# A change to a kernel

A Trainium2 kernel in raw Bass. Each change is traced through the code before it is run; then its result is given, and at the end why.

## The inputs

From the reference program:

~~~python
D_MODEL = 1024
BATCH = 1
SEQ = 256
DEPTH = 2
NORM_EPS = 1e-6
D_FF = 256 * ((8 * D_MODEL // 3 + 255) // 256)
CHUNK = 64
MIX_W = D_MODEL
M_DH = 64
M_W = MIX_W // 4
M_HEADS = M_W // M_DH
R_DH = 64
R_W = MIX_W // 4
R_HEADS = R_W // R_DH
ROPE_BASE = 10000.0
G_DH = 128
G_W = MIX_W - M_W - R_W
G_HEADS = G_W // G_DH
CONV_K = 4
IN_SIZES = (M_W, M_W, M_W, M_W, M_HEADS, M_HEADS,
            R_W, R_W, R_W, R_W,
            G_W, G_W, G_W, G_W, G_HEADS, G_HEADS)
IN_W = sum(IN_SIZES)
D_MIX = D_MODEL
GLA_HEADS = 4
GLA_WIDTH = D_MIX // 2
GLA_DV = GLA_WIDTH // GLA_HEADS
GLA_DK = GLA_DV // 2
GLA_GATE_RANK = 16
GLA_GATE_NORMALIZER = 16.0
SGU_WIDTH = D_MIX - GLA_WIDTH
SGU_GROUPS = 4
SGU_GROUP_DIM = SGU_WIDTH // SGU_GROUPS
SGU_WINDOW = 128
COL_Q = GLA_HEADS * GLA_DK
COL_K = GLA_HEADS * GLA_DK
COL_V = GLA_WIDTH
COL_R = GLA_WIDTH
COL_A = GLA_GATE_RANK
COL_SU = SGU_WIDTH
COL_SV = SGU_WIDTH
PEER_HEADS = 8
PEER_NKEYS = 128
PEER_TOPK = 16
PEER_DQ = 256
def setup_inputs(seed=0):
    out = dict(first_inputs(seed))
    for name, value in second_inputs(seed + 1).items():
        if name != "x":
            out[name + "_2"] = value
    return out
def setup_inputs(seed=0):
    import zlib
    import numpy as np
    out = dict(_drawn_inputs(seed))
    spreads = {}
    factors = {'m_i_bias': 64.0,
     'm_out_norm': 4.452,
     'r_out_norm': 4.469,
     'g_out_norm': 3.413,
     'ffn2_norm': 3.595,
     'b_gate_2': 4.482,
     'gla_norm_g_2': 7.229,
     'sgu_ln_g_2': 7.656,
     'sgu_ln_b_2': 18.335,
     'sgu_b_2': 17.37}
    for name, (base, spread) in spreads.items():
        noise = np.random.default_rng([zlib.crc32(name.encode()), seed]).standard_normal(out[name].shape)
        drawn = base * np.exp(spread * noise) if base else spread * noise
        out[name] = __import__('jax').numpy.asarray(drawn.astype(out[name].dtype))
    for name, factor in factors.items():
        out[name] = (out[name] * factor).astype(out[name].dtype)
    return out
~~~

## The kernel

This version passes the check below. Parts that the changes do not touch are left out, as marked.

~~~python
from contextlib import ExitStack
import numpy as np
import concourse.bass as bass
from concourse import mybir
F32 = mybir.dt.float32
U32 = mybir.dt.uint32
F32R = mybir.dt.float32r
F16 = mybir.dt.float16
ALU = mybir.AluOpType
ACT = mybir.ActivationFunctionType
AX_X = mybir.AxisListType.X
P = 128
D = 1024
T = 256
NB = T // P
DC = D // P
DEPTH = 2
D_FF = 2816
FT = D_FF // P
SBUF_BASE = 16512
RING = 3
SPLIT = 3
NKEYS = 128
TOPK = 16
PH = 8
HK = PH * TOPK
# ... lines 27 to 31 left out
UNITS_BODY = 12
U_FIRST = 92
POOL_LOWS = 18
EXP_AT = (19, 39, 76)
ZEROED = 16
# ... lines 37 to 43 stand in the diff
C_RET, C_COS, C_SIN, C_N1 = 0, 1024, 1088, 1152
P_FFN1, P_MIX, P_FFN2, P_Y, P_CONV = 0, 8, 16, 24, 32
# ... lines 46 to 50 left out
Q_TOK = Q_K1 + 256
Q_N = Q_TOK + 1
# ... lines 53 to 78 left out
    for part, stages in parts:
# ... lines 80 to 86 left out
def build_program(nc, x, stream, consts, consts1, levels, p1, p2, swt, wa, wgu, rows1, rows2, rows3, out):
    ctx = ExitStack()
    with ctx:
        def sem(name):
            return ctx.enter_context(nc.semaphore(name))
# ... lines 92 to 100 stand in the diff
        wsp = at("wsp", place, [P, SPLIT, 2, 1024], F32R)
        place += 4 * SPLIT * 2048
# ... lines 103 to 121 stand in the diff
        topi = at("topi", place + 1024, [P, 2 * PH, TOPK], U32)
        posi = at("posi", place + 3072, [P, PH, TOPK], U32)
# ... lines 124 to 127 left out
        pr2 = at("pr2", place, [P, DEPTH, Q_N])
        place += -(-4 * DEPTH * Q_N // 32) * 32
        st = at("st", place, [P, 32])
        moments = st[:, 24:28].rearrange("p (b s) -> p b s", b=NB)
        gmx = at("gmx", place + 128, [P, PH])
# ... lines 133 to 136 left out
        back = (back0, back1, back23[:, 0, :], back23[:, 1, :])
        assert SBUF_BASE + place + 1248 + 1024 <= nc.sbuf_usable_end and SBUF_BASE >= nc.sbuf_base
        W = [ctx.enter_context(nc.psum_tensor(f"work{i}", [P, 512], F32)) for i in range(4)]
        ACC = [ctx.enter_context(nc.psum_tensor(f"acc{i}", [P, 512], F32)) for i in range(4)]
        ident = cst[:, C_ID:C_ID + 128]
# ... lines 142 to 144 left out
        used = [0]
# ... lines 146 to 232 left out
        used[0] = mark
# ... lines 234 to 249 left out
        sq2 = area(512)
# ... lines 251 to 258 stand in the diff
        slot_loaded = [sem(f"slot_loaded{i}") for i in range(RING)]
        unit_done = sem("unit_done")
# ... lines 261 to 274 left out
        h_back = sem("h_back")
# ... lines 276 to 281 stand in the diff
        zeroed = sem("zeroed")
        scattered = sem("scattered")
        oh_equal = sem("oh_equal")
# ... lines 285 to 291 stand in the diff
        high_done = sem("high_done")
# ... lines 293 to 296 left out
        act_low = sem("act_low")
# ... lines 298 to 301 left out
        def ev(name):
            if name not in named:
                named[name] = sem(name)
            return named[name]
# ... lines 306 to 309 left out
        class Group:
            def __init__(self, part, name):
                self.k, self.j, self.u = BASE[part, name]
            def bank(self, q):
                return W[(self.k + q) % 4]
            def claim(self, pe, q, it=0):
                n = (self.k + q) // 4
                if n > 0:
                    pe.wait_ge(bank_free[(self.k + q) % 4], n + it)
            def ready(self, eng, q):
                eng.wait_ge(job_done, self.j + q + 1)
            def ready_unit(self, eng, i, it=0):
                eng.wait_ge(unit_done, self.u + i + 1 + it)
            def free(self, ins, q):
                ins.then_inc(bank_free[(self.k + q) % 4], 1)
            def freed(self, eng, q, it=0):
                eng.wait_ge(bank_free[(self.k + q) % 4], (self.k + q) // 4 + 1 + it)
            def unit(self, pe, i, it=0):
                n = self.u + i
                pe.wait_ge(low_done, n + 1 + it)
                return wsp[:, n % SPLIT, :, :]
        class Pairs(Group):
            def bank(self, c):
                return W[(self.k + c // 2) % 4][:, T * (c % 2):T * (c % 2) + T]
            def both(self, c):
                return W[(self.k + c // 2) % 4][:, :]
            def free(self, ins, c, n=1):
# ... lines 337 to 344 stand in the diff
            def __call__(self, ins):
# ... lines 346 to 348 left out
        class Splitter:
            def __init__(self, eng, high):
                self.eng, self.high, self.next = eng, high, 0
            def one(self, n, it=0, body=6):
                src, dst = ring[:, n % RING, :], wsp[:, n % SPLIT, :, :]
                if self.high:
                    self.eng.wait_ge(slot_loaded[n % RING], 16 * (n // RING + 1) + (16 * body // RING) * it)
                    if n >= SPLIT:
                        self.eng.wait_ge(unit_done, n - SPLIT + 1 + body * it)
                    self.eng.activation(dst[:, 0, :], src, ACT.Copy).then_inc(high_done, 1)
                else:
                    self.eng.wait_ge(high_done, n + 1 + body * it)
                    self.eng.tensor_tensor(dst[:, 1, :], src, dst[:, 0, :].bitcast(F32), ALU.subtract)\
                        .then_inc(low_done, 1)
            def upto(self, n):
                while self.next <= min(n, UNITS - 1):
                    self.one(self.next)
                    self.next += 1
# ... lines 367 to 381 left out
        def _(sp):
            sp.dma_start(h[:, 0, :], x[0:P, :]).then_inc(x_in[0], 16)
            sp.dma_start(h[:, 1, :], x[P:T, :]).then_inc(x_in[1], 16)
            sp.dma_start(cst[:, :], consts).then_inc(first_in, 16)
            sp.dma_start(pr1[:, :, :], p1.rearrange("l p n -> p l n")).then_inc(first_in, 16)
            for n in range(RING):
                sp.dma_start(ring[:, n, :], stream[n]).then_inc(slot_loaded[n], 16)
            def load(n, it=0, body=0):
                sp.wait_ge(low_done, n - RING + 1 + body * it)
                sp.dma_start(ring[:, n % RING, :], stream[bass.ds(it * body + n, 1)].rearrange("a p n -> p (a n)"))\
                  .then_inc(slot_loaded[n % RING], 16)
            def loads(a, b):
                rounds = (b - a) // RING
                if rounds > 1:
# ... lines 396 to 398 left out
                    a += RING * rounds
                for n in range(a, min(b, UNITS)):
# ... lines 401 to 415 stand in the diff
                U, U2, V = (Group(f"peer{l}", name) for name in ("U", "U2", "V"))
# ... lines 417 to 423 left out
                for q in range(full * UNITS_BODY, NKEYS - 2):
                    load(U.u + ahead + q)
                    if q < U_FIRST:
                        act_out(U, l, q, q)
# ... lines 428 to 434 stand in the diff
                for q in range(NKEYS - 2, NKEYS):
                    act_out(U2, l, q, q - U_FIRST)
                sp.wait_ge(unit_done, V.u)
                second_back(l, 2)
                second_back(l, 3)
# ... lines 440 to 446 stand in the diff
                with sp.Fori(0, full) as it:
                    for q in range(UNITS_BODY):
# ... lines 449 to 455 left out
            for b in range(NB):
                sp.wait_ge(ev("out_ready"), b + 1)
                sp.dma_start(out[P * b:P * b + P, :], h[:, b, :]).then_inc(stored, 16)
            sp.wait_ge(stored, 16 * NB)
        served = [0]
        def serve(pool, a, times=1):
            for _ in range(times):
                served[0] += 1
                pool.wait_ge(ev("square_ready"), served[0])
                pool.tensor_tensor(a, a, mhalf.broadcast_to(a.shape), ALU.pow).then_inc(ev("rsqrt_ready"), 1)
# ... lines 466 to 486 left out
        def _(pool):
            def load_rows(a, b):
                pool.dma_start(rows[:, 0:a.shape[0]], a.partition_broadcast(P)).then_inc(rows_in, 16)
                pool.dma_start(rows[:, 1024:1024 + b.shape[0]], b.partition_broadcast(P)).then_inc(rows_in, 16)
# ... lines 491 to 512 left out
            for l in range(DEPTH):
# ... lines 514 to 538 left out
                pool.dma_start(saved, h).then_inc(h_saved, 16)
                pool.wait_ge(h_saved, 16 * (l + 1))
                U = Group(f"peer{l}", "U")
                first = U.u + 3
                pool.wait_ge(low_done, first)
                with pool.Fori(0, POOL_LOWS // RING) as it:
                    for n in range(first, first + RING):
                        pool.wait_ge(high_done, n + 1 + RING * it)
# ... lines 547 to 553 stand in the diff
                        pool.wait_ge(scattered, ROUND * (PH * l + i))
                    for n in range(TOPK * i, TOPK * i + TOPK):
# ... lines 556 to 568 stand in the diff
        def _(pe):
            PARTS = ((0, 0), (0, 1), (1, 0))
            def busy_bank(G, q, n):
                G.claim(pe, q)
                for _ in range(n):
                    pe.matmul(G.bank(q)[:, :], lhsT=xsp[:, 0, 6, 0:128],
                              rhs=xcs[:, 4, :, :].rearrange("p s t -> p (s t)"), start=True, stop=True)
            def product_unit(G, i, out_, it=0, x=None):
                w = G.unit(pe, i, it)
                for c in range(DC):
                    if x is not None:
# ... lines 580 to 583 left out
                mm.then_inc(unit_done, 1)
            def wide_unit(G, i, out_, it=0, x=None):
# ... lines 586 to 593 left out
                mm.then_inc(unit_done, 1)
            def norm_xT(part, src, first, second, busy, between=None):
                G = Pairs(part, "xT")
                for q in range(4):
                    G.claim(pe, q)
                for _ in range(busy):
                    pe.matmul(G.both(6), lhsT=xsp[:, 0, 6, 0:128], rhs=xcs[:, 4, :, :].rearrange("p s t -> p (s t)"),
                              start=True, stop=True)
                for c in range(DC):
                    if c == 0:
                        pe.wait_ge(ev(first[0]), first[1])
                    elif c == DC // 2 and first[0] == "xs_ready":
                        pe.wait_ge(ev(first[0]), first[1] + 1)
                    pe.transpose(G.bank(c)[:, 0:128], src[:, 0, 128 * c:128 * c + 128], ident)
                if between is not None:
                    acc_claim(pe, between)
                    for _ in range(6):
                        pe.matmul(ACC[0][:, :], lhsT=xsp[:, 0, 6, 0:128],
                                  rhs=xcs[:, 4, :, :].rearrange("p s t -> p (s t)"), start=True, stop=True)
                for c in range(DC):
                    if c == 0:
                        pe.wait_ge(ev(second[0]), second[1])
                    elif c == DC // 2 and second[0] == "xs_ready":
# ... lines 617 to 632 left out
            def down_unit(G, i, act, first, last, it=0):
                w = G.unit(pe, i, it)
                for b in range(NB):
                    order = [(m, n) for n in range(2) for m in range(3)] if last else [(m, n) for m in range(3) for n in range(2)]
                    for m, n in order:
                        pa, pw = PARTS[m]
                        mm = pe.matmul(ACC[2 * b + n][:, :], lhsT=act[:, pa, 128 * b:128 * b + 128],
                                       rhs=w[:, pw, 512 * n:512 * n + 512],
                                       start=(first and m == 0), stop=(last and m == 2))
                        if last and m == 2 and n == 0:
                            mm.then_inc(ev("half_block"), 1)
                    if last and b == 0:
                        mm.then_inc(ev("first_block"), 1)
                mm.then_inc(unit_done, 1)
# ... lines 647 to 1087 left out
            def peer(part, l):
# ... lines 1089 to 1119 left out
                pe.wait_ge(ev("sel_ready"), 3 * (l + 1))
# ... lines 1121 to 1124 left out
                U2 = Group(part, "U2")
                for q in range(U_FIRST, NKEYS):
                    U2.claim(pe, q - U_FIRST)
                    product_unit(U2, q - U_FIRST, U2.bank(q - U_FIRST)[:, 0:T])
                    for g in range(groups_behind(q - 1), groups_behind(q)):
# ... lines 1130 to 1133 left out
                        slot = oh[:, g % OH_SLOTS]
# ... lines 1135 to 1138 left out
                        mm.then_inc(g_done, 1)
                G = Group(part, "V")
                pe.wait_ge(g_moved, GROUPS * (l + 1))
# ... lines 1142 to 1148 stand in the diff
                    for q in range(6):
# ... lines 1150 to 1155 stand in the diff
                mix1(f"mix1{l}", l)
                ffn(f"ffn2{l}", 3 * l + 3, (2 * l + 1) * FT)
# ... lines 1158 to 1161 left out
        def _(act):
            step = Chain(act, act_step)
            split = Splitter(act, True)
            def xsp_highs(part, name, gain, first=0, n=DC, dst=xsp):
                G = Group(part, name)
                for q in range(n):
                    c = first + q
                    G.ready(act, q)
                    act.activation(dst[:, 0, c, :], G.bank(q)[:, 0:T], ACT.Copy,
                                   scale=1.0 if gain is None else gain[:, c:c + 1]).then_inc(xsp_high, 1)
# ... lines 1172 to 1218 left out
                def gate(t, it=0):
                    G.freed(act, 2 * t, it)
                    if tiles + t >= 2:
                        act.wait_ge(prod_done, tiles + t - 1 + 2 * it)
                    act.activation(sil[:, t % 2, :], gsum[:, t % 2, :], ACT.Silu).then_inc(silu_done, 1)
# ... lines 1224 to 1481 left out
            def peer(part, l):
# ... lines 1483 to 1491 left out
                for q in range(4):
                    G.ready(act, q)
                    G.free(act.activation(sc1[:, 512 * q:512 * q + 512], G.bank(q)[:, :], ACT.Copy), q)
                G, U2 = Group(part, "U"), Group(part, "U2")
# ... lines 1496 to 1510 stand in the diff
                exponentials(0, selv[:, 0, 2, 0:HK // 2])
# ... lines 1512 to 1514 left out
                exponentials(2, selv[:, 1, 2, :])
                activate_all(EXP_AT[2], U_FIRST)
# ... lines 1517 to 1554 stand in the diff
            for l in range(DEPTH):
                ffn(f"ffn1{l}", l, P_FFN1, f"ffn2{l - 1}" if l else None, 2 * l * FT)
# ... lines 1557 to 1564 left out
        def _(dve):
            step = Chain(dve, dve_step)
            ts, tt, stt = dve.tensor_scalar, dve.tensor_tensor, dve.scalar_tensor_tensor
# ... lines 1568 to 1605 left out
            def rms(part, gain):
                rms_scale()
                for b in range(NB):
                    scaled()
                    for n in range(2):
                        s = slice(512 * n, 512 * n + 512)
                        ts(xs[:, b, s], h[:, b, s], st[:, 2 + b:3 + b], None, ALU.mult).then_inc(ev("xs_ready"), 1)
# ... lines 1613 to 1620 left out
                    dve.wait_ge(first_in, 32)
# ... lines 1622 to 1634 stand in the diff
                    hs = h[:, b, 512 * n:512 * n + 512]
# ... lines 1636 to 1643 left out
            def add_to_h(part, last, scale_acc, scale_h):
                add_block(0, last, scale_acc, scale_h)
                add_block(1, last, scale_acc, scale_h)
                h_added(dve, part)
            def ffn(part, l, gain, tiles):
# ... lines 1649 to 1665 left out
                def low(t, it=0):
                    dve.wait_ge(prod_done, tiles + t + 1 + 2 * it)
                    dve.wait_ge(act_high, tiles + t + 1 + 2 * it)
                    tt(hsp[:, t % 2, 1, :], prod[:, t % 2, :], hsp[:, t % 2, 0, :].bitcast(F32), ALU.subtract)\
                        .then_inc(act_low, 1)
# ... lines 1671 to 1686 left out
                gate_sum(FT - 1)
                split.upto(G.u + 3 * FT - 1)
# ... lines 1689 to 1695 stand in the diff
                    summed[0] += 1
                    dve.wait_ge(ev("head_sums"), summed[0])
                    ts(ss[:, b, :], ss[:, b, :], 1.0 / d, eps, ALU.mult, ALU.add).then_inc(ev("square_ready"), 1)
# ... lines 1699 to 1707 left out
            def mix1(part, l):
# ... lines 1709 to 1953 left out
                for b in range(NB):
                    summed[0] += 1
                    dve.wait_ge(ev("head_sums"), summed[0])
                    ts(ssq[:, b, :], ssq[:, b, :], 1.0 / 128, EPS1, ALU.mult, ALU.add).then_inc(ev("square_ready"), 1)
# ... lines 1958 to 1967 left out
                ins.then_inc(ev("y_ready"), 1)
# ... lines 1969 to 1975 stand in the diff
                for b in range(NB):
# ... lines 1977 to 1991 left out
                if part is None:
                    dve.memset(st[:, 31:32], 0.0).then_inc(side_free, 1)
# ... lines 1994 to 2018 left out
            def mix2(part, l):
# ... lines 2020 to 2108 left out
                dve.memset(st[:, 31:32], 0.0).then_inc(rows_free, 1)
# ... lines 2110 to 2125 left out
                dve.memset(st[:, 30:31], 0.0).then_inc(ev("y_ready"), 1)
# ... lines 2127 to 2133 stand in the diff
                step(dve.match_replace(tmp, vals[:, 0:8], src, LOWEST))
# ... lines 2135 to 2138 left out
            def peer(part, l):
                split.upto(Group(part, "tt").u + 1)
                x_lows(part, None)
                U = Group(part, "U")
# ... lines 2143 to 2183 left out
                def less_the_first(b, first, n):
                    g3 = by_head(b, first, n)
# ... lines 2186 to 2188 left out
                def gates_of(b, first, n):
                    exps[0] += 1
                    g3 = by_head(b, first, n)
# ... lines 2192 to 2199 stand in the diff
                    step(ts(spots[:, k], selv[:, 0, 0, k], 256.0, pr2[:, l, Q_TOK:Q_TOK + 1], ALU.mult, ALU.add))
# ... lines 2201 to 2212 left out
                dve.wait_ge(low_done, split.next)
# ... lines 2214 to 2219 left out
                dve.memset(st[:, 31:32], 0.0).then_inc(acc_free, 1)
# ... lines 2221 to 2251 left out
                for m in range(2):
# ... lines 2253 to 2258 stand in the diff
                S = Group(part, "selT")
# ... lines 2260 to 2267 left out
                def one_hot(g):
                    n = GROUPS * l + g
                    if g >= OH_SLOTS:
                        dve.wait_ge(g_done, n - OH_SLOTS + 1)
                    slot = oh[:, g % OH_SLOTS]
# ... lines 2273 to 2275 left out
                def gate_parts(g):
                    n = GROUPS * l + g
                    dve.wait_ge(oh_equal, n + 1)
                    slot = oh[:, g % OH_SLOTS]
# ... lines 2280 to 2289 left out
                U2 = Group(part, "U2")
# ... lines 2291 to 2302 stand in the diff
                gate(1)
# ... lines 2304 to 2307 left out
                for q in range(NKEYS - 4, NKEYS):
# ... lines 2309 to 2320 stand in the diff
                    low(j)
# ... lines 2322 to 2328 stand in the diff
            for l in range(DEPTH):
# ... lines 2330 to 2376 left out
    first = {n: u for n, (_, _, u) in BASE.items()}
    def put(part, name, a, i=0, step=1):
# ... lines 2379 to 2399 left out
        for name, at, n in (("ttk", 0, 4), ("ttv", 4, 4), ("ttq0", 8, 2), ("ttq1", 10, 2), ("ttm0", 12, 2), ("ttm1", 14, 2)):
# ... lines 2401 to 2404 left out
        for at, name in ((P_FFN1, "ffn1_norm"), (P_MIX, "mix_norm"), (P_FFN2, "ffn2_norm")):
# ... lines 2406 to 2411 left out
        gates = np.concatenate([s[4], s[5], s[14], s[15]], 1)
# ... lines 2413 to 2433 left out
    rows2 = np.stack([np.stack([v["ln_in_g_2"], v["ln_in_b_2"]])] +
                     [np.stack([v[f"ln{n}_g_2"][l], v[f"ln{n}_b_2"][l]]) for l in range(DEPTH) for n in (1, 2)])
# ... lines 2436 to 2452 left out
~~~

## The check

Each version is built for the chip and then run in the instruction-level simulator with its race detector on. The run must end, and the outputs must be finite and agree with the reference within bounds. A version can fail by a data race, a semaphore race, a deadlock, NaN or inf, wrong values, a read of memory that it has not written, or a refusal by the build. The simulator fills memory that was never written with NaN and refuses most reads of bytes that still belong to an earlier tile. The race detector takes semaphore waits and drains, with what follows from them, as order. Queue order serves between TensorE's matmuls and transposes, except in the row-tile case below; on another engine it does not order a compute instruction's write after an earlier compute instruction's read, whatever the distance. It also counts as data races, when nothing orders them, two engines on one PSUM bank and 32-partition quadrant, reads included; two matmuls from different row tiles of one tiling mode into one bank and quadrant; and two Pool instructions in which different Q7 cores both read or both write the same 16 partitions, the cores being counted from each operand's start partition. A wait on an engine's compute instruction covers its earlier compute instructions. Most reads of SBUF or PSUM bytes last written under another tensor's name are refused, padding included.

## Change 1, to the kernel above

~~~diff
--- before.py
+++ after.py
@@ -37,7 +37,20 @@
 RESTORE_AT = 40
 OH_SLOTS = 3
 GATE_SCALE = 2.0 ** 15
-GROUPS = P // 4
+FETCHED = 64
+TD = T - FETCHED
+KEPT = TD - P
+GROUPS = KEPT // 4
+HALF_K = TOPK // 2
+ROWS = PH * HALF_K
+SLOTS = 7
+ROUNDS = ROWS // SLOTS
+BY_POOL = (1, 3, 5)
+BATCH = 16
+BATCHES = ROWS // BATCH
+SEGMENTS = ((0, 2, 1), (2, 4, 2), (4, 6, 3), (6, 9, 4))
+ROW_AT = (1, 2, 4, 6, 7, 9, 11)
+USES = [len(range(s, ROWS, SLOTS)) for s in range(SLOTS)]
 ROUND = 16 * TOPK
 C_ID, C_TRI, C_ONE, C_IOTA = 0, 128, 256, 384
 C_N = C_IOTA + 128
@@ -92,9 +105,22 @@
         def at(name, place, shape, dt=F32):
             t = nc.alloc_sbuf_tensor_at(name, shape, dt, offset=SBUF_BASE + place)
             return t[tuple(slice(0, n) for n in shape)]
-        arena = at("arena", 0, [P, NKEYS * T])
+        arena = at("arena", 0, [P, NKEYS * TD])
         ysp = at("ysp", 0, [P, 2, 4, T], F32R)
         scratch = at("scratch", 0, [P, NKEYS * T])
+        place = 4 * NKEYS * TD
+        fetched = at("fetched", place, [P, SLOTS, D])
+        place += 4 * SLOTS * D
+        acts = at("acts", place, [P, 4, P])
+        place += 16 * P
+        gidx = at("gidx", place, [P, 2, HK], U32)
+        place += 8 * HK
+        fgate = at("fgate", place, [P, HK])
+        place += 4 * HK
+        coef = at("coef", place, [P, ROWS])
+        place += 4 * ROWS
+        assert place <= 4 * NKEYS * T
+        packed = fetched[:, 0, :]
         place = 4 * NKEYS * T
         ring = at("ring", place, [P, RING, 1024])
         place += 4 * RING * 1024
@@ -103,19 +129,22 @@
         xcs = at("xsp", place, [P, DC, 2, T], F32R)
         xsp = xcs.rearrange("p c s t -> p s c t")
         back23 = at("back23", place, [P, 2, T])
+        row_total = at("row_total", place + 2048, [P, D])
+        row_total2 = at("row_total2", place + 2048 + 4 * D, [P, D])
+        fold = at("fold", place + 2048 + 8 * D, [P, 192])
         place += 16384
         h = at("h", place, [P, NB, D])
         sc1 = at("scores", place, [P, 2048])
         rows = at("rows_sb", place + 8192, [P, 2048])
         oh = at("one_hots", place, [P, OH_SLOTS, 3, 2, NKEYS, 2], F16)
         selT = at("selT", place + 8192 + 4 * 1280, [P, 4, P], F16)
-        acts = at("acts", place + 8192 + 4 * 1536, [P, 4, P])
         hits = at("hits", place + 8192 + 4 * 768, [P, 2048], F16)
         topf2 = at("topf2", place + 8192 + 4 * 1792, [P, 2 * PH, TOPK, 2], F16)
         cst = at("cst", place + 16384, [P, C_N])
         iota2 = at("iota2", place + 16384 + 4 * C_TRI, [P, NKEYS, 2], F16)
         place += 16384 + 4 * C_N
         hsp = at("hsp", place, [P, 2, 2, T], F32R)
+        gsp = at("gsp", place, [P, 2, TD, 2], F32R)
         spots = at("spots", place + 2048, [P, HK], U32)
         back1 = at("back1", place + 4096, [P, T])
         topv = at("topv", place, [P, 2 * PH, TOPK])
@@ -251,8 +280,9 @@
         ssq2 = area(NB, 4)
         bst = area(NB, 6)
         bag = area(NB, 2)
+        assert used[0] <= NKEYS * TD
         qT = arena[:, 0:16 * T].rearrange("p (a t) -> p a t", a=16)
-        gates = arena[:, :].rearrange("p (j t) -> p j t", j=NKEYS)[:, :, P:T]
+        gates = arena[:, :].rearrange("p (j t) -> p j t", j=NKEYS)[:, :, P:TD]
         selv = rows[:, 0:3 * 2 * HK].rearrange("p (b s k) -> p b s k", b=NB, s=3)
         cand = rows[:, 768:1792].rearrange("p (h n) -> p h n", h=PH // 2)
         cand2 = rows[:, 1792:2048]
@@ -276,6 +306,7 @@
         saved = nc.dram_tensor("h_saved_dram", (P, NB, D), F32, kind="Internal").ap()
         second_dram = [nc.dram_tensor(f"second_dram{l}", (NKEYS * P * T, 1), F32, kind="Internal").ap() for l in range(DEPTH)]
         second_rows = [d.rearrange("(j p t) o -> j p (t o)", j=NKEYS, p=P) for d in second_dram]
+        value_rows = stream.rearrange("n p d -> (n p) d")
         row_dram = [nc.dram_tensor(f"row_dram{l}", (4, T), F32, kind="Internal").ap() for l in range(DEPTH)]
         rows_out = sem("rows_out")
         bm_in = sem("bm_in")
@@ -285,7 +316,15 @@
         oh_ready = sem("oh_ready")
         g_done = sem("g_done")
         g_moved = sem("g_moved")
-        acts_out = sem("acts_out")
+        rows_moved = sem("rows_moved")
+        gates_moved = sem("gates_moved")
+        row_in = [sem(f"row_in{i}") for i in range(SLOTS)]
+        elem_in = [sem(f"elem_in{b}") for b in range(BATCHES)]
+        totals_clear = sem("totals_clear")
+        row_scaled = sem("row_scaled")
+        used_dve = sem("used_dve")
+        used_pool = sem("used_pool")
+        packed_out = sem("packed_out")
         acts_slot = [sem(f"acts_slot{i}") for i in range(4)]
         back_in = [sem(f"back_in{i}") for i in range(4)]
         gated = sem("gated")
@@ -337,8 +376,11 @@
                 ins.then_inc(bank_free[(self.k + c // 2) % 4], n)
             def freed(self, eng, c):
                 eng.wait_ge(bank_free[(self.k + c // 2) % 4], (self.k + c // 2) // 4 + 1 + c % 2)
-        def spills(slot):
-            return len([j for j in range(U_FIRST, NKEYS) if j % 4 == slot])
+        SPILLS = NKEYS // 4
+        def by_dve(m):
+            return len([n for n in range(m) if n % SLOTS not in BY_POOL])
+        def by_pool(m):
+            return len([n for n in range(m) if n % SLOTS in BY_POOL])
         class Chain:
             def __init__(self, eng, semaphore):
                 self.eng, self.sem, self.n = eng, semaphore, 0
@@ -401,15 +443,12 @@
                     load(n)
             def act_out(U, l, j, q, it=0):
                 U.freed(sp, q, (UNITS_BODY // 4) * it)
-                if j < U_FIRST:
-                    sp.dma_start(second_rows[l][bass.ds(it * UNITS_BODY + j, 1)][:, :, P:T].rearrange("a p t -> p (a t)"),
-                                 arena[:, bass.ds(it * (UNITS_BODY * T) + j * T + P, P)]).then_inc(acts_out, 16)
-                else:
-                    sp.dma_start(second_rows[l][j][:, P:T], acts[:, j % 4, :]).then_inc(acts_slot[j % 4], 16)
+                sp.dma_start(second_rows[l][bass.ds(it * UNITS_BODY + j, 1)][:, :, P:T].rearrange("a p t -> p (a t)"),
+                             acts[:, j % 4, :]).then_inc(acts_slot[j % 4], 16)
             def second_back(l, j, it=0):
                 if j >= 4:
                     sp.wait_ge(gated, NKEYS * l + j - 3 + it * UNITS_BODY)
-                sp.dma_start(back[j % 4], second_rows[l][bass.ds(it * UNITS_BODY + j, 1)].rearrange("a p t -> p (a t)"))\
+                sp.dma_start(back[j % 4][:, 0:TD], second_rows[l][bass.ds(it * UNITS_BODY + j, 1)][:, :, 0:TD].rearrange("a p t -> p (a t)"))\
                   .then_inc(back_in[j % 4], 16)
             at_unit = RING
             for l in range(DEPTH):
@@ -428,7 +467,8 @@
                     else:
                         act_out(U2, l, q, q - U_FIRST)
                     if q == NKEYS - 6:
-                        sp.wait_ge(acts_out, 16 * U_FIRST * (l + 1))
+                        for s in range(4):
+                            sp.wait_ge(acts_slot[s], 16 * (SPILLS * l + 1))
                         sp.wait_ge(scattered, ROUND * PH * (l + 1))
                         second_back(l, 0)
                         second_back(l, 1)
@@ -440,7 +480,7 @@
                 load(U.u + ahead + NKEYS - 2)
                 load(U.u + ahead + NKEYS - 1)
                 for s in range(4):
-                    sp.wait_ge(acts_slot[s], 16 * (l + 1) * spills(s))
+                    sp.wait_ge(acts_slot[s], 16 * SPILLS * (l + 1))
                 for j in range(4, 7):
                     second_back(l, j)
                 full = (NKEYS - 7) // UNITS_BODY
@@ -547,7 +587,33 @@
                         dst = wsp[:, n % SPLIT, :, :]
                         pool.tensor_tensor(dst[:, 1, :], ring[:, n % RING, :], dst[:, 0, :].bitcast(F32), ALU.subtract)                            .then_inc(low_done, 1)
                 pool.wait_ge(zeroed, 16 * ZEROED * (l + 1))
+                def low_halves(a):
+                    return a.rearrange("p (h k) -> p h k", h=PH)[:, :, 0:HALF_K]
+                def high_halves(a):
+                    return a.rearrange("p (h k) -> p h k", h=PH)[:, :, HALF_K:TOPK]
+                def place_of(m):
+                    return TOPK * (m // HALF_K) + m % HALF_K
+                def fetch(m):
+                    r, k = m % SLOTS, place_of(m)
+                    if m >= SLOTS:
+                        if r in BY_POOL:
+                            pool.wait_ge(used_pool, by_pool(ROWS) * l + by_pool(m - SLOTS + 1))
+                        else:
+                            pool.wait_ge(used_dve, by_dve(ROWS) * l + by_dve(m - SLOTS + 1))
+                    pool.indirect_dma_start(out=fetched[:, r, :], out_offset=None, in_=value_rows,
+                                            in_offset=bass.IndirectOffsetOnAxis(gidx[:, 0, k:k + 1], 0))\
+                        .then_inc(row_in[r], 16)
+                def fetch_act(m):
+                    k = place_of(m)
+                    pool.indirect_dma_start(out=coef[:, m:m + 1], out_offset=None, in_=second_dram[l],
+                                            in_offset=bass.IndirectOffsetOnAxis(gidx[:, 1, k:k + 1], 0))\
+                        .then_inc(elem_in[m // BATCH], 16)
                 for i in range(PH):
+                    if i == PH - 1:
+                        pool.wait_ge(ev("sel_ready"), 3 * (l + 1))
+                        for w in range(2):
+                            pool.dma_start(low_halves(gidx[0:64, w, :]), high_halves(gidx[64:P, w, :])).then_inc(rows_moved, 16)
+                        pool.dma_start(low_halves(fgate[0:64, :]), high_halves(fgate[64:P, :])).then_inc(gates_moved, 16)
                     if i % (PH // 2) == 0:
                         pool.wait_ge(ev("sel_ready"), 3 * l + i // (PH // 2) + 1)
                     if PH * l + i:
@@ -556,13 +622,41 @@
                         pool.indirect_dma_start(out=second_dram[l], in_=selv[:, 0, 2, n:n + 1], in_offset=None,
                                                 out_offset=bass.IndirectOffsetOnAxis(spots[:, n:n + 1], 0),
                                                 compute_op=ALU.add).then_inc(scattered, 16)
-                pool.wait_ge(scattered, ROUND * PH * (l + 1))
-                pool.wait_ge(g_done, GROUPS * (l + 1))
-                pool.wait_ge(gated, NKEYS * l + RESTORE_AT)
-                pool.dma_start(h, saved).then_inc(h_back, 16)
+                pool.wait_ge(rows_moved, 32 * (l + 1))
+                for m in range(SLOTS):
+                    fetch(m)
+                pool.wait_ge(unit_done, Group(f"peer{l}", "V").u)
+                pool.memset(row_total, 0.0)
+                pool.memset(row_total2, 0.0).then_inc(totals_clear, 1)
                 for s in range(4):
-                    pool.wait_ge(acts_slot[s], 16 * (l + 1) * spills(s))
-                load_rows(rows2[2 * l + 2, 0], rows2[2 * l + 2, 1])
+                    pool.wait_ge(acts_slot[s], 16 * SPILLS * (l + 1))
+                for m in range(BATCH):
+                    fetch_act(m)
+                more = BATCH
+                for t in range(ROUNDS):
+                    for r in range(SLOTS):
+                        m = SLOTS * t + r
+                        if r in BY_POOL:
+                            n = by_pool(ROWS) * l + by_pool(m)
+                            pool.wait_ge(row_scaled, n + 1)
+                            pool.wait_ge(totals_clear, l + 1)
+                            if n:
+                                pool.wait_ge(used_pool, n)
+                            pool.tensor_tensor(row_total2, row_total2, fetched[:, r, :], ALU.add).then_inc(used_pool, 1)
+                        if m + SLOTS < ROWS:
+                            fetch(m + SLOTS)
+                        while more < min(ROWS, BATCH + (4 * m + 6) // 3):
+                            fetch_act(more)
+                            more += 1
+                    if t == 3:
+                        pool.wait_ge(scattered, ROUND * PH * (l + 1))
+                        pool.wait_ge(g_done, GROUPS * (l + 1))
+                        pool.wait_ge(gated, NKEYS * l + RESTORE_AT)
+                        pool.dma_start(h, saved).then_inc(h_back, 16)
+                        load_rows(rows2[2 * l + 2, 0], rows2[2 * l + 2, 1])
+                pool.wait_ge(used_dve, by_dve(ROWS) * (l + 1))
+                pool.wait_ge(used_pool, by_pool(ROWS) * (l + 1))
+                pool.tensor_tensor(row_total, row_total, row_total2, ALU.add).then_inc(ev("rows_added"), 1)
                 serve(pool, moments[:, 0, 1:2])
                 serve(pool, moments[:, 1, 1:2])
         @block.tensor
@@ -1142,7 +1236,23 @@
                 def value_unit(i, first, last, it=None):
                     n = 0 if it is None else it
                     pe.wait_ge(act_low, n * 6 + (TILES + NKEYS * l + i + 1))
-                    down_unit(G, i, hsp[:, i % 2, :, :], first, last, 6 * n)
+                    w = G.unit(pe, i, 6 * n)
+                    both = gsp[:, i % 2, :, :].rearrange("p t s -> p (t s)")
+                    act = gsp[:, i % 2, :, :]
+                    for m in range(2):
+                        for n in range(2):
+                            mm = pe.matmul(ACC[2 + n][:, :], lhsT=both[:, 2 * P:2 * TD], rhs=w[:, m, 512 * n:512 * n + 512],
+                                           start=(first and m == 0), stop=(last and m == 1))
+                    if last:
+                        mm.then_inc(ev("packed_done"), 1)
+                    order = [(m, n) for n in range(2) for m in range(3)] if last else [(m, n) for m in range(3) for n in range(2)]
+                    for m, n in order:
+                        pa, pw = PARTS[m]
+                        mm = pe.matmul(ACC[n][:, :], lhsT=act[:, 0:P, pa], rhs=w[:, pw, 512 * n:512 * n + 512],
+                                       start=(first and m == 0), stop=(last and m == 2))
+                        if last and m == 2 and n == 0:
+                            mm.then_inc(ev("half_block"), 1)
+                    mm.then_inc(unit_done, 1)
                 value_unit(0, True, False)
                 value_unit(1, False, False)
                 with pe.Fori(0, 20) as it:
@@ -1150,6 +1260,13 @@
                         value_unit(2 + q, False, False, it)
                 for q in range(122, 128):
                     value_unit(q, False, q == 127)
+                pe.wait_ge(ev("rows_added"), l + 1)
+                for n in range(2):
+                    pe.wait_ge(packed_out, 2 * l + n + 1)
+                    c = slice(512 * n, 512 * n + 512)
+                    pe.matmul(ACC[2 + n][:, :], lhsT=fold[:, 64:192], rhs=row_total[:, c], start=True, stop=False)
+                    mm = pe.matmul(ACC[2 + n][:, :], lhsT=fold[:, 0:P], rhs=packed[:, c], start=False, stop=True)
+                    mm.then_inc(ev("first_block" if n else "half_block"), 1)
             pe.wait_ge(first_in, 32)
             for l in range(DEPTH):
                 ffn(f"ffn1{l}", 3 * l + 1, 2 * l * FT)
@@ -1496,15 +1613,21 @@
                 def activate(q, it=0):
                     split.one(G.u + q + 3, it, UNITS_BODY)
                     G.ready_unit(act, q, it * UNITS_BODY)
-                    G.free(act.activation(arena[:, bass.ds(it * (UNITS_BODY * T) + q * T, T)], G.bank(q)[:, 0:T], ACT.Gelu), q)
+                    if q >= 4:
+                        act.wait_ge(acts_slot[q % 4], 16 * (SPILLS * l + q // 4) + (4 * UNITS_BODY) * it)
+                    act.activation(arena[:, bass.ds(it * (UNITS_BODY * TD) + q * TD, P)], G.bank(q)[:, 0:P], ACT.Gelu)
+                    G.free(act.activation(acts[:, q % 4, :], G.bank(q)[:, P:T], ACT.Gelu), q)
                 def exponentials(n, g):
                     act.wait_ge(ev("smx_ready"), 3 * l + n + 1)
                     act.activation(g, g, ACT.Exp).then_inc(ev("smx_exp"), 1)
                 def activate_all(first, last):
                     rounds = (last - first) // UNITS_BODY
-                    with act.Fori(0, rounds) as it:
-                        for q in range(first, first + UNITS_BODY):
-                            activate(q, it)
+                    if rounds > 1:
+                        with act.Fori(0, rounds) as it:
+                            for q in range(first, first + UNITS_BODY):
+                                activate(q, it)
+                    else:
+                        rounds = 0
                     for q in range(first + rounds * UNITS_BODY, last):
                         activate(q)
                 activate_all(0, EXP_AT[0])
@@ -1517,38 +1640,53 @@
                 split.next = G.u + U_FIRST + 3
                 V = Group(part, "V")
                 def stage(j, it=0):
-                    act.wait_ge(gated, it * 6 + (NKEYS * l + j + 1))
+                    act.wait_ge(gated, it * 12 + (NKEYS * l + j + 1))
                     if j >= 2:
-                        V.ready_unit(act, j - 2, it * 6)
-                    act.activation(hsp[:, j % 2, 0, :], arena[:, bass.ds(it * (6 * T) + j * T, T)], ACT.Copy)\
+                        V.ready_unit(act, j - 2, it * 12)
+                    act.activation(gsp[:, j % 2, :, 0], arena[:, bass.ds(it * (12 * TD) + j * TD, TD)], ACT.Copy)\
                        .then_inc(act_high, 1)
+                def scale_row(m, it=0):
+                    r = m % SLOTS
+                    act.wait_ge(row_in[r], 16 * (USES[r] * l + m // SLOTS + 1) + 16 * it)
+                    act.activation(fetched[:, r, :], fetched[:, r, :], ACT.Copy, scale=coef[:, bass.ds(it * SLOTS + m, 1)])\
+                       .then_inc(row_scaled, 1)
                 for q in range(U_FIRST, NKEYS):
                     i = q - U_FIRST
                     split.upto(G.u + q + 3)
                     U2.ready_unit(act, i)
-                    if i >= 4:
-                        act.wait_ge(acts_slot[q % 4], 16 * (spills(q % 4) * l + i // 4))
-                    act.activation(arena[:, q * T:q * T + P], U2.bank(i)[:, 0:P], ACT.Gelu)
+                    act.wait_ge(acts_slot[q % 4], 16 * (SPILLS * l + q // 4))
+                    act.activation(arena[:, q * TD:q * TD + P], U2.bank(i)[:, 0:P], ACT.Gelu)
                     U2.free(act.activation(acts[:, q % 4, :], U2.bank(i)[:, P:T], ACT.Gelu), i)
                     if q == NKEYS - 2:
                         stage(0)
                     for g in range(groups_behind(q - 1), groups_behind(q)):
-                        if g == 0:
-                            act.wait_ge(acts_out, 16 * U_FIRST * (l + 1))
                         act.wait_ge(g_done, GROUPS * l + g + 1)
                         act.activation(gates[:, :, 4 * g:4 * g + 4],
                                        ACC[g % 4][:, :].rearrange("p (t j) -> p j t", t=4), ACT.Copy,
                                        scale=1.0 / GATE_SCALE).then_inc(g_moved, 1)
                 stage(1)
                 G = V
-                with act.Fori(0, 20) as it:
-                    for j in range(2, 8):
-                        stage(j, it)
-                        split.one(G.u + j + 1, it)
+                split.next = G.u + 3
+                for j in range(2, 14):
+                    stage(j)
+                    split.upto(G.u + j + 1)
+                for first, last, batches in SEGMENTS:
+                    act.wait_ge(ev("coef_ready"), BATCHES * l + batches)
+                    with act.Fori(0, last - first) as it:
+                        for j in range(12):
+                            k = 14 + 12 * first + j
+                            stage(k, it)
+                            split.one(G.u + k + 1, it, 12)
+                            if j in ROW_AT and ROW_AT.index(j) in BY_POOL:
+                                scale_row(SLOTS * first + ROW_AT.index(j), it)
                 split.next = G.u + 123
                 for j in range(122, 128):
                     stage(j)
                     split.upto(G.u + j + 1)
+                act.wait_ge(ev("packed_done"), l + 1)
+                act.wait_ge(used_dve, by_dve(ROWS) * (l + 1))
+                for n in range(2):
+                    act.activation(packed[:, 512 * n:512 * n + 512], ACC[2 + n][:, :], ACT.Copy).then_inc(packed_out, 1)
                 split.upto(G.u + 129)
                 ln_squares()
             yg = pr2[:, :, Q_GAIN:Q_GAIN + 8]
@@ -1622,13 +1760,13 @@
                 x_lows(part, gain)
             blocks = [0]
             def add_block(b, last, scale_acc, scale_h, sums=False):
-                G, i = last
+                G, i, folded = last
                 if b == 0:
                     blocks[0] += 1
                 for n in range(2):
                     if n == 0:
                         dve.wait_ge(ev("half_block"), NB * (blocks[0] - 1) + b + 1)
-                    elif b == 0:
+                    elif (b == 0) != folded:
                         dve.wait_ge(ev("first_block"), blocks[0])
                     else:
                         G.ready_unit(dve, i)
@@ -1689,7 +1827,7 @@
                 up(FT - 1)
                 low(FT - 1)
                 split.upto(G.u + 3 * FT)
-                add_to_h(part, (G, 3 * FT - 1), 0.5, 1.0)
+                add_to_h(part, (G, 3 * FT - 1, False), 0.5, 1.0)
             summed = [0]
             def head_norms(G, q, d, eps, dst, gate, buf, ss):
                 for b in range(NB):
@@ -1969,7 +2107,7 @@
                 split.upto(Group(part, "wout0").u + 4)
                 xsp_lows(part, "yT1", pr1[:, l, P_Y:P_Y + 8], 4, 4)
                 split.upto(Group(part, "wout1").u + 4)
-                add_to_h(part, (Group(part, "wout1"), 3), 1.0, 1.0)
+                add_to_h(part, (Group(part, "wout1"), 3, False), 1.0, 1.0)
             normed = [0]
             def layer_norm(n, part=None, last=None):
                 normed[0] += 1
@@ -2127,7 +2265,7 @@
                 split.upto(K.u + 21)
                 xsp_lows(part, "yT1", yg[:, l, :], 4, 4)
                 split.upto(Group(part, "wout").u + DC)
-                layer_norm(3 * l + 2, part, (Group(part, "wout"), DC - 1))
+                layer_norm(3 * l + 2, part, (Group(part, "wout"), DC - 1, False))
             def top16(vals, idx, src, tmp, between=None):
                 step(dve.max(vals[:, 0:8], src))
                 step(dve.max_index(idx[:, 0:8], vals[:, 0:8], src))
@@ -2192,8 +2330,35 @@
                     dve.wait_ge(ev("smx_exp"), exps[0])
                     step(dve.tensor_reduce(gmx[:, 0:n], g3, AX_X, ALU.add))
                     step(dve.reciprocal(gmx[:, 0:n], gmx[:, 0:n]))
-                    tt(g3, g3, gmx[:, 0:n].unsqueeze(2).broadcast_to([P, n, TOPK]), ALU.mult)\
-                        .then_inc(ev("sel_ready"), 1)
+                    by = gmx[:, 0:n].unsqueeze(2).broadcast_to([P, n, TOPK])
+                    if b:
+                        step(tt(fgate.rearrange("p (h k) -> p h k", h=n), g3, by, ALU.mult))
+                    tt(g3, g3, by, ALU.mult).then_inc(ev("sel_ready"), 1)
+                def rows_of():
+                    e = cand2[:, 0:HK]
+                    step(stt(e, selv[:, 1, 1, :], 128.0, selv[:, 1, 0, :], ALU.mult, ALU.add))
+                    step(ts(gidx[:, 0, :], e, float(P * Group(part, "V").u), None, ALU.add))
+                    step(ts(e, e, 0.5, 256.0, ALU.add, ALU.mult))
+                    step(ts(gidx[:, 1, :], e, pr2[:, l, Q_TOK:Q_TOK + 1], None, ALU.add))
+                def coefficients(b):
+                    m = slice(BATCH * b, BATCH * (b + 1))
+                    if b == 0:
+                        dve.wait_ge(gates_moved, 16 * (l + 1))
+                    dve.wait_ge(elem_in[b], 16 * BATCH * (l + 1))
+                    c = coef[:, m].rearrange("p (h k) -> p h k", k=HALF_K)
+                    heads = BATCH // HALF_K
+                    g = fgate.rearrange("p (h k) -> p h k", k=TOPK)[:, heads * b:heads * (b + 1), 0:HALF_K]
+                    step(tt(c, c, g, ALU.mult))
+                    dve.memset(st[:, 31:32], 0.0).then_inc(ev("coef_ready"), 1)
+                def add_row(m, it=0):
+                    r = m % SLOTS
+                    n = by_dve(ROWS) * l + by_dve(m)
+                    per_round = SLOTS - len(BY_POOL)
+                    dve.wait_ge(row_in[r], 16 * (USES[r] * l + m // SLOTS + 1) + 16 * it)
+                    if n:
+                        dve.wait_ge(used_dve, n + per_round * it)
+                    stt(row_total, fetched[:, r, :], coef[:, bass.ds(it * SLOTS + m, 1)], row_total, ALU.mult, ALU.add)\
+                        .then_inc(used_dve, 1)
                 def spots_of(first, n):
                     k = slice(TOPK * first, TOPK * (first + n))
                     step(stt(selv[:, 0, 0, k], selv[:, 0, 1, k], 128.0, selv[:, 0, 0, k], ALU.mult, ALU.add))
@@ -2253,6 +2418,7 @@
                     low_next()
                     look_up(1, 0, PH, m, low_next)
                 less_the_first(1, 0, PH)
+                rows_of()
                 low_next(3)
                 gates_of(1, 0, PH)
                 split.upto(U.u + U_FIRST + 1)
@@ -2291,12 +2457,12 @@
                 V = Group(part, "V")
                 def gate(j, it=0):
                     dve.wait_ge(back_in[j % 4], 16 * (NKEYS // 4) * l + 16 * (j // 4 + 1) + 48 * it)
-                    a = arena[:, bass.ds(it * (12 * T) + j * T, T)]
-                    tt(a, a, back[j % 4], ALU.mult).then_inc(gated, 1)
+                    a = arena[:, bass.ds(it * (12 * TD) + j * TD, TD)]
+                    tt(a, a, back[j % 4][:, 0:TD], ALU.mult).then_inc(gated, 1)
                 def low(j, it=0):
                     dve.wait_ge(act_high, it * 12 + (TILES + NKEYS * l + j + 1))
-                    tt(hsp[:, j % 2, 1, :], arena[:, bass.ds(it * (12 * T) + j * T, T)],
-                       hsp[:, j % 2, 0, :].bitcast(F32), ALU.subtract).then_inc(act_low, 1)
+                    tt(gsp[:, j % 2, :, 1], arena[:, bass.ds(it * (12 * TD) + j * TD, TD)],
+                       gsp[:, j % 2, :, 0].bitcast(F32), ALU.subtract).then_inc(act_low, 1)
                 dve.wait_ge(g_moved, GROUPS * (l + 1))
                 gate(0)
                 split.upto(V.u - 1)
@@ -2309,12 +2475,28 @@
                     U2.freed(dve, q - U_FIRST)
                 split.upto(V.u + 2)
                 gate(2)
-                with dve.Fori(0, 10) as it:
-                    for j in range(2, 14):
-                        gate(j + 1, it)
-                        low(j, it)
-                        split.one(V.u + j + 1, it, 12)
+                for j in range(2, 14):
+                    gate(j + 1)
+                    low(j)
+                    split.upto(V.u + j + 1)
+                    if j == 4:
+                        step(dve.memset(fold, 0.0))
+                        turns = ident.rearrange("p (t s) -> p t s", s=2)
+                        step(tt(fold[:, 0:64], turns[:, :, 0], turns[:, :, 1], ALU.add))
+                        step(tt(fold[:, 128:192], ident[:, 0:64], ident[:, 64:128], ALU.add))
+                dve.wait_ge(totals_clear, l + 1)
+                for first, last, batches in SEGMENTS:
+                    coefficients(batches - 1)
+                    with dve.Fori(0, last - first) as it:
+                        for j in range(12):
+                            k = 14 + 12 * first + j
+                            gate(k + 1, it)
+                            low(k, it)
+                            split.one(V.u + k + 1, it, 12)
+                            if j in ROW_AT and ROW_AT.index(j) not in BY_POOL:
+                                add_row(SLOTS * first + ROW_AT.index(j), it)
                 split.next = V.u + 123
+                add_row(ROWS - 1)
                 for j in range(122, 128):
                     if j + 1 < NKEYS:
                         gate(j + 1)
@@ -2322,7 +2504,7 @@
                     split.upto(V.u + j + 1)
                 dve.wait_ge(h_back, 16 * (l + 1))
                 dve.memset(st[:, 31:32], 0.0).then_inc(side_free, 1)
-                layer_norm(3 * l + 3, part, (V, NKEYS - 1))
+                layer_norm(3 * l + 3, part, (V, NKEYS - 1, True))
             yg = pr2[:, :, Q_GAIN:Q_GAIN + 8]
             for b in range(NB):
                 dve.wait_ge(x_in[b], 16)
~~~

### Trace

1. The hunks, in order.
- Constants: `TD`=192, `GROUPS`=16, `ROWS`=64, `SLOTS`=7, `ROUNDS`=9, `BATCHES`=4, `USES`=[10,9,9,9,9,9,9].
- `arena` shrinks; `fetched`, `acts`, `gidx`, `fgate`, `coef` follow it; `packed` is slot 0.
- `row_total`, `row_total2`, `fold` lie over `xsp`; `gsp` over `hsp`.
- `assert used[0]`; `gates` takes columns 128:192.
- `value_rows`; new semaphores; `acts_out` removed; `SPILLS`=32.
- SP: every spill goes through `acts` and `acts_slot`; `second_back` reads 0:192.
- Pool: index moves, `fetch`, `fetch_act`, memsets, adds, restore at `t == 3`.
- PE: new `value_unit`; fold matmuls into `ACC[2]`, `ACC[3]`.
- ACT: `activate`, `stage`, `scale_row`, `packed` copies.
- DVE: `folded`, `rows_of`, `coefficients`, `add_row`, `fold` built.

2. Space behind `arena`: 98304 + 28672 + 2048 + 1024 + 512 + 256 = 130816 ≤ 131072, so that assert holds. The value of `used[0]` and the body of `groups_behind` are left out.

3. `acts` ring. `activate` skips the wait for q < 4. Is such a q inside a `Fori`? The last span (76,92) has one round and is unrolled, and so is (0,19). A 19→39 span would have one round and a 39→76 span three; those calls are left out. For q=39, it=1 (key 51, slot 3) the wait is 16·9+48 = 16·12, the twelve earlier spills of that slot. SP's `16 * (SPILLS * l + 1)` covers rows 0 to 3, the rows that `second_back` 0 to 3 read. The second spill of a slot is issued only after ACT has waited for the first, so one DMA meets that count. The dropped `acts_out` wait guarded spills out of `arena`, which no longer exist.

4. Indices. `e` = 128·j + p, formed as in `spots_of`. The value row is `P * V.u + e`. The element is (e+0.5)·256 + token = 256e+128+token, a column that `act_out` writes, if `Q_TOK` holds the partition's token. The largest is near 4.2 M, below 2^24. The moves copy the high halves of partitions 64:128 into the low halves of 0:64 after `sel_ready` ≥ 3(l+1), which DVE increments after `rows_of` and the `fgate` product. `rows_moved` is waited at its full 32.

5. Can `fetch_act` meet a scatter or spill in flight in `second_dram`? Pool first waits `acts_slot[s]` ≥ 16·32(l+1). Spills 123 to 127 are issued by SP after its `scattered` wait at q=122. Both writers have landed.

6. Row counts. The segments cover m ≤ 13, 27, 41, 62 with batches up to 16, 32, 48, 64. Pool has issued 32 element fetches at m=11 (50//3=16), 48 at m=23 and 64 at m=35, each inside the segment before the one that needs them, so `coefficients` does not block a row that Pool waits for. k runs 14 to 121 and both `split.next` become u+123. Row 63 is the tenth use of slot 0: `row_in[0]` ≥ 160, fetched after `used_dve` ≥ `by_dve(57)`. The `gated` ≥ 40 wait at t=3 is met, since round 3 spans k=50 to 61.

7. `add_row` has `if n:`. For l=0, m=0, n is 0, so trip it=1 (row 7) has no `used_dve` wait. Is the read of `row_total` unordered after row 6? Row 6 is added at k=25. `gate(27)` follows it at k=26. At k=27 `low(27)` waits `act_high` of `stage(27)`, which waited `gated` ≥ 28, the increment of `gate(27)`. A wait on that instruction covers the earlier add, and row 7 comes after `low(27)`. The chain orders the pair.

8. Pool adds wait `row_scaled`, `totals_clear` and `used_pool` ≥ n; all operands start at partition 0, so each Q7 core keeps its own partitions. `scale_row` waits `row_in` and `coef_ready`. Whether a register-offset `scale` operand builds, the Trainium skill does not say.

9. `gsp` takes 3072 bytes; slot 1 (1536 to 3072) covers `spots` (2048 to 2560). `stage(1)` waits `gated` ≥ 2, behind `back_in[1]`, behind SP's `scattered` wait, so `spots` is no longer read. PE reads both halves after `act_low`.

10. Values. `both[:, 256:384]` puts token t, part s on output partition 2t+s. `fold[:, 0:64]` adds these pairs into partitions 0:64, with columns 64:128 zero. `fold[:, 64:192]` sends p and p+64 to 64 + p mod 64. In `ACC[2+n]` only the first matmul has `start`; the Trainium skill, PSUM — Partial Sum Buffer, states that such a matmul clears the bits of its bank and the next one accumulates. ACT reads the bank after `packed_done`, PE rewrites it after `packed_out`. With `folded`, b=0 takes `half_block` then `ready_unit`; b=1 takes the second `half_block` then `first_block`. Those four increments exist. `packed` is written after the full `used_dve` count.

11. Overlay on `xsp`, writes. Pool's memsets wait `unit_done` ≥ V.u, after the last U2 product. DVE's `fold` memset at j=4 follows `high_done` for unit V.u+5, for which ACT waited `unit_done` ≥ V.u+3. No write overtakes a PE read.

12. Overlay on `xsp`, later reads. `xcs` is [P,8,2,256] in 4-byte elements, 2048 bytes per chunk c. `back23` covers 0 to 2048, `row_total` 2048 to 6144, `row_total2` 6144 to 10240, `fold` 10240 to 11008. The filler matmuls in `busy_bank` and `norm_xT` read `lhsT=xsp[:, 0, 6, 0:128]`, bytes 12288 to 12800, untouched, and `rhs=xcs[:, 4, :, :]`, bytes 8192 to 10240. Before the change only chunk 0 was overlaid, so chunk 4 kept the name `xsp`. Now those bytes are the upper half of `row_total2`, written by `pool.memset(row_total2, 0.0)` and 27 adds per layer.

13. Who rewrites chunk 4 as `xsp` before the next filler? In `norm_xT` the loop `for _ in range(busy)` stands before the first transpose, and the six `between` matmuls stand before the second block's transposes. The new contents of `xsp` derive from those banks, so in a `norm_xT` that follows `peer` of layer 0 both filler groups read chunk 4 while it is still last written under `row_total2`. The diff adds no line that rewrites it and leaves the filler operands unchanged. PE waited `rows_added`, so the read is ordered and is no race; it is a read under another tensor's name, which the check refuses. The calls that give `busy` and `between` after `peer0` are left out.

14. Weighing. The counts, waits and banks of steps 3 to 11 close on printed lines. The one fault followed to a failure is step 13: it does not depend on the schedule, and it falls at the first filler matmul after `peer` of layer 0, provided that call passes a nonzero `busy` or a `between`. A build refusal over the strided float32r `lhsT`, the register-offset scalars or `used[0]` would come earlier, but no printed line shows one. The forecast is a refused read of `xcs[:, 4]`, whose bytes belong to `row_total2`.

Verdict before the run: it reads memory that it has not written, or goes out of bounds (chance of passing: 17 in 100).

### Result

The version read memory that it had not written, or went out of bounds.

~~~text
RuntimeError: Attempt to read data for sbuf tensor xsp_59 (id: 16) accessed memory that's potentially conflicting with
  - row_total2_62 (line 106, 
~~~

## Trying a fix

Step 13 found it: `xsp_59` is the fillers' `xcs[:, 4, :, :]`, bytes 8192 to 10240, inside `row_total2_62`. Line 106, where the message is cut, is the allocation in `at`. Moving the overlays off chunks 4 and 6 keeps the filler operands.

~~~diff
--- before.py
+++ after.py
@@ -129,8 +129,8 @@
         xcs = at("xsp", place, [P, DC, 2, T], F32R)
         xsp = xcs.rearrange("p c s t -> p s c t")
-        back23 = at("back23", place, [P, 2, T])
-        row_total = at("row_total", place + 2048, [P, D])
-        row_total2 = at("row_total2", place + 2048 + 4 * D, [P, D])
-        fold = at("fold", place + 2048 + 8 * D, [P, 192])
+        back23 = at("back23", place + 10240, [P, 2, T])
+        row_total = at("row_total", place, [P, D])
+        row_total2 = at("row_total2", place + 4 * D, [P, D])
+        fold = at("fold", place + 14336, [P, 192])
         place += 16384
         h = at("h", place, [P, NB, D])
~~~

The totals fill chunks 0 to 3, `back23` chunk 5 and `fold` part of chunk 7, ending at 15104 of 16384. Chunks 4 and 6 keep their `xsp` bytes for the fillers. The existing `unit_done` and `high_done` waits still place the writes after the last product. The risk is a left-out read of stale chunk 5 or 7, or a fault in layer 1 or in the values that the refusal hid. Chance of passing: 73 in 100.

The patched version passed the check.

The run confirms that the new addresses pass the check; the patched version was not run on a chip. The patch cures the fault: the fillers no longer read overlaid bytes. It adds no wait and gives up no part of the change. The cause's "Moving the overlays off chunks 4 and 6" is loose: chunk 6 was never overlaid. That left-out lines read nothing stale rested on a guess. The four moves were not tested singly.

## Why change 1 failed

The check refuses most reads of SBUF or PSUM bytes last written under another tensor's name; the message reports such a read. On the printed lines of the passing kernel only `back23` (0 to 2048) overlaid `xsp`, so chunk 4 kept its name for the fillers.

If the reader is a filler after `peer`, as step 13 has it, only the checker objects: PE's read follows its `rows_added` wait, and the fillers' products are scratch, as they were in the passing kernel. The failing version was not run on a chip either.

The trace in hindsight. Steps 12 and 13 decided it, and both hold. Step 13 rested on left-out lines, the calls that give `busy` and `between` and the writers of `xsp`; the message confirms the tensor pair, not the instruction. Steps 2 and 3 also rested on left-out lines (`used[0]`, `groups_behind`, the middle `activate_all` spans), and step 4 assumed the contents of `Q_TOK`. The runs settle the build doubts: the strided float32r `lhsT`, the register-offset scalars and the `used[0]` assert were accepted. The patched version differs only in the addresses of `back23`, `row_total`, `row_total2` and `fold`, so the counts, waits and banks that steps 3 to 10 follow are unchanged in the run that passed; the byte ranges of step 12 are those of the failing version.

To carry over. When a change places a new tensor over the bytes of an existing one, map the byte ranges and list every reader of the old name, unchanged filler matmuls included. For each reader that can run after a write under the new name, check that those bytes are rewritten under the old name in between.
